# Reassigning which first-layer modulation columns are computed on TensorE rows and which on VectorE sums, with new hook positions in the first feed-forward

A Trainium2 kernel in Tile, reviewed for correctness before it was run.

## The reference

~~~python
import jax, jax.numpy as jnp
from jax import lax
import numpy as np
D_MODEL = 1024
BATCH = 1
SEQ = 512
DEPTH = 2
GRID_W = 64
CTX_LEN = 256
D_FF = 2752
N_MOD = 9
EPS = 1e-6
D_FOURIER = D_MODEL // 2
FOURIER_CH = 128
FOURIER_GROUPS = D_FOURIER // FOURIER_CH
D_SGU = D_MODEL // 2
SGU_CH = 128
SGU_GROUPS = D_SGU // SGU_CH
CHUNK = 128
HEAD_DIM = 128
N_HEADS = D_MODEL // HEAD_DIM
N_KV_HEADS = 2
GROUP = N_HEADS // N_KV_HEADS
ROPE_AXIS_DIM = HEAD_DIM // 2
ROPE_THETA = 10000.0
Q_BLOCK = 128
kernel_name = "hybrid_fnet_gmlp_gqa_dit_prefix"
def rms_norm(x, g):
    xf = x.astype(jnp.float32)
    y = xf * lax.rsqrt(jnp.mean(jnp.square(xf), axis=-1, keepdims=True) + EPS)
    return (y * g.astype(jnp.float32)).astype(x.dtype)
def adaln(cvec, w_mod, b_mod):
    m = jax.nn.silu(cvec) @ w_mod + b_mod
    m = m.reshape(m.shape[0], 1, N_MOD, D_MODEL)
    return [m[:, :, i] for i in range(N_MOD)]
def modulated_norm(x, g, shift, scale):
    return rms_norm(x, g) * (1 + scale) + shift
def swiglu(h, w_gu, w_down):
    gate, up = jnp.split(h @ w_gu, 2, axis=-1)
    return (jax.nn.silu(gate) * up) @ w_down
def ffn_half_step(x, mods, g, w_gu, w_down):
    shift, scale, gate = mods
    return x + 0.5 * gate * swiglu(modulated_norm(x, g, shift, scale), w_gu, w_down)
def fourier_mix(a):
    b_, n, _ = a.shape
    a4 = a.reshape(b_, n, FOURIER_GROUPS, FOURIER_CH).astype(jnp.float32)
    f = jnp.fft.fftn(a4, axes=(1, 3), norm="ortho").real
    return f.reshape(b_, n, D_FOURIER).astype(a.dtype)
def chunk_sgu(u, v, g_v, w_s, b_s):
    b_, n, _ = v.shape
    vh = rms_norm(v.reshape(b_, n, SGU_GROUPS, SGU_CH), g_v)
    vc = vh.reshape(b_, n // CHUNK, CHUNK, SGU_GROUPS, SGU_CH)
    mixed = jnp.einsum('hpq,bcqhd->bcphd', w_s, vc) + b_s.T[None, None, :, :, None]
    return u * mixed.reshape(b_, n, D_SGU)
def fourier_sgu_mixer(h, w_in, g_v, w_s, b_s, w_out):
    a, uv = jnp.split(h @ w_in, [D_FOURIER], axis=-1)
    u, v = jnp.split(jax.nn.gelu(uv), 2, axis=-1)
    out = jnp.concatenate([fourier_mix(a), chunk_sgu(u, v, g_v, w_s, b_s)], axis=-1)
    return out @ w_out
def axial_angles(rows):
    row = jnp.repeat(jnp.arange(rows, dtype=jnp.float32), GRID_W)
    col = jnp.tile(jnp.arange(GRID_W, dtype=jnp.float32), rows)
    inv_freq = ROPE_THETA ** (-jnp.arange(0, ROPE_AXIS_DIM, 2, dtype=jnp.float32) / ROPE_AXIS_DIM)
    return row[:, None] * inv_freq, col[:, None] * inv_freq
def rotate(x, ang):
    full = jnp.concatenate([ang, ang], axis=-1)[:, None, :]
    cos = jnp.cos(full).astype(x.dtype)
    sin = jnp.sin(full).astype(x.dtype)
    x1, x2 = jnp.split(x, 2, axis=-1)
    return x * cos + jnp.concatenate([-x2, x1], axis=-1) * sin
def axial_rope(x, ang_row, ang_col):
    xr, xc = jnp.split(x, 2, axis=-1)
    return jnp.concatenate([rotate(xr, ang_row), rotate(xc, ang_col)], axis=-1)
def project_kv(kv, g_k):
    b_, n, _ = kv.shape
    k, v = jnp.split(kv, 2, axis=-1)
    k = rms_norm(k.reshape(b_, n, N_KV_HEADS, HEAD_DIM), g_k)
    return k, v.reshape(b_, n, N_KV_HEADS, HEAD_DIM)
def project_q(q, g_q):
    b_, n, _ = q.shape
    return rms_norm(q.reshape(b_, n, N_HEADS, HEAD_DIM), g_q)
def gqa_attend(q, k, v):
    b_, nq = q.shape[:2]
    qg = q.reshape(b_, nq, N_KV_HEADS, GROUP, HEAD_DIM)
    s = jnp.einsum('bqkgd,bskd->bkgqs', qg, k, preferred_element_type=jnp.float32) * (HEAD_DIM ** -0.5)
    p = jax.nn.softmax(s, axis=-1).astype(v.dtype)
    o = jnp.einsum('bkgqs,bskd->bqkgd', p, v)
    return o.reshape(b_, nq, N_HEADS * HEAD_DIM)
def blocked_attention(q, k_all, v_all):
    b_, n = q.shape[:2]
    n_blk = n // Q_BLOCK
    qb = jnp.moveaxis(q.reshape(b_, n_blk, Q_BLOCK, N_HEADS, HEAD_DIM), 1, 0)
    o = lax.map(lambda qblk: gqa_attend(qblk, k_all, v_all), qb)
    return jnp.moveaxis(o, 0, 1).reshape(b_, n, N_HEADS * HEAD_DIM)
def setup_inputs(seed: int = 0) -> dict:
    key = jax.random.key(seed)
    ks = jax.random.split(key, 24)
    n_even = (DEPTH + 1) // 2
    n_odd = DEPTH // 2
    def nrm(k, shape, fan_in, s=1.0):
        return s * jax.random.normal(k, shape, jnp.float32) * (fan_in ** -0.5)
    def gain(k, shape):
        return 1.0 + 0.05 * jax.random.normal(k, shape, jnp.float32)
    return {
        "x": jax.random.normal(ks[0], (BATCH, SEQ, D_MODEL), jnp.float32),
        "c": jax.random.normal(ks[1], (BATCH, D_MODEL), jnp.float32),
        "ctx": jax.random.normal(ks[2], (BATCH, CTX_LEN, D_MODEL), jnp.float32),
        "c_ctx": jax.random.normal(ks[3], (D_MODEL,), jnp.float32),
        "w_mod": nrm(ks[4], (DEPTH, D_MODEL, N_MOD * D_MODEL), D_MODEL, 0.5),
        "b_mod": 0.02 * jax.random.normal(ks[5], (DEPTH, N_MOD * D_MODEL), jnp.float32),
        "g_ffn1": gain(ks[6], (DEPTH, D_MODEL)),
        "w_ffn1_gu": nrm(ks[7], (DEPTH, D_MODEL, 2 * D_FF), D_MODEL),
        "w_ffn1_down": nrm(ks[8], (DEPTH, D_FF, D_MODEL), D_FF),
        "g_mix": gain(ks[9], (DEPTH, D_MODEL)),
        "g_ffn2": gain(ks[10], (DEPTH, D_MODEL)),
        "w_ffn2_gu": nrm(ks[11], (DEPTH, D_MODEL, 2 * D_FF), D_MODEL),
        "w_ffn2_down": nrm(ks[12], (DEPTH, D_FF, D_MODEL), D_FF),
        "g_final": gain(ks[13], (D_MODEL,)),
        "w_in_ab": nrm(ks[14], (n_even, D_MODEL, D_FOURIER + 2 * D_SGU), D_MODEL),
        "g_v": gain(ks[15], (n_even, SGU_GROUPS, SGU_CH)),
        "w_s": nrm(ks[16], (n_even, SGU_GROUPS, CHUNK, CHUNK), CHUNK, 0.5),
        "b_s": 1.0 + 0.02 * jax.random.normal(ks[17], (n_even, SGU_GROUPS, CHUNK), jnp.float32),
        "w_out_ab": nrm(ks[18], (n_even, D_FOURIER + D_SGU, D_MODEL), D_FOURIER + D_SGU),
        "w_qkv": nrm(ks[19], (n_odd, D_MODEL, (N_HEADS + 2 * N_KV_HEADS) * HEAD_DIM), D_MODEL),
        "g_q": gain(ks[20], (n_odd, HEAD_DIM)),
        "g_k": gain(ks[21], (n_odd, HEAD_DIM)),
        "w_o": nrm(ks[22], (n_odd, N_HEADS * HEAD_DIM, D_MODEL), N_HEADS * HEAD_DIM),
    }
def reference(x, c, ctx, c_ctx, w_mod, b_mod, g_ffn1, w_ffn1_gu, w_ffn1_down, g_mix,
              g_ffn2, w_ffn2_gu, w_ffn2_down, g_final, w_in_ab, g_v, w_s, b_s, w_out_ab,
              w_qkv, g_q, g_k, w_o):
    n_tok = x.shape[1]
    ROWS = n_tok // GRID_W
    ang_row, ang_col = axial_angles(ROWS)
    q_cols = N_HEADS * HEAD_DIM
    for l in range(DEPTH):
        last = l == DEPTH - 1
        even = l % 2 == 0
        j = l // 2
        mx = adaln(c, w_mod[l], b_mod[l])
        mc = adaln(c_ctx[None], w_mod[l], b_mod[l])
        ctx_live = (not last) or (not even)
        x = ffn_half_step(x, mx[0:3], g_ffn1[l], w_ffn1_gu[l], w_ffn1_down[l])
        if ctx_live:
            ctx = ffn_half_step(ctx, mc[0:3], g_ffn1[l], w_ffn1_gu[l], w_ffn1_down[l])
        hx = modulated_norm(x, g_mix[l], mx[3], mx[4])
        if even:
            out_x = fourier_sgu_mixer(hx, w_in_ab[j], g_v[j], w_s[j], b_s[j], w_out_ab[j])
            if not last:
                hc = modulated_norm(ctx, g_mix[l], mc[3], mc[4])
                out_c = fourier_sgu_mixer(hc, w_in_ab[j], g_v[j], w_s[j], b_s[j], w_out_ab[j])
        else:
            hc = modulated_norm(ctx, g_mix[l], mc[3], mc[4])
            qkv_x = hx @ w_qkv[j]
            q_x = axial_rope(project_q(qkv_x[..., :q_cols], g_q[j]), ang_row, ang_col)
            k_x, v_x = project_kv(qkv_x[..., q_cols:], g_k[j])
            k_x = axial_rope(k_x, ang_row, ang_col)
            if last:
                k_c, v_c = project_kv(hc @ w_qkv[j][:, q_cols:], g_k[j])
            else:
                qkv_c = hc @ w_qkv[j]
                k_c, v_c = project_kv(qkv_c[..., q_cols:], g_k[j])
                q_c = project_q(qkv_c[..., :q_cols], g_q[j])
                out_c = gqa_attend(q_c, k_c, v_c) @ w_o[j]
            k_all = jnp.concatenate([k_x, k_c], axis=1)
            v_all = jnp.concatenate([v_x, v_c], axis=1)
            out_x = blocked_attention(q_x, k_all, v_all) @ w_o[j]
        x = x + mx[5] * out_x
        x = ffn_half_step(x, mx[6:9], g_ffn2[l], w_ffn2_gu[l], w_ffn2_down[l])
        if not last:
            ctx = ctx + mc[5] * out_c
            ctx = ffn_half_step(ctx, mc[6:9], g_ffn2[l], w_ffn2_gu[l], w_ffn2_down[l])
    return rms_norm(x, g_final)
_drawn_inputs = setup_inputs
def setup_inputs(seed=0):
    import zlib
    import numpy as np
    out = dict(_drawn_inputs(seed))
    spreads = {}
    factors = {'ctx': 5.036,
     'g_ffn1': 5.199,
     'g_mix': 4.412,
     'g_ffn2': 5.621,
     'g_v': 8.0,
     'b_s': 8.0,
     'g_q': 8.0,
     'g_k': 8.0}
    for name, (base, spread) in spreads.items():
        noise = np.random.default_rng([zlib.crc32(name.encode()), seed]).standard_normal(out[name].shape)
        drawn = base * np.exp(spread * noise) if base else spread * noise
        out[name] = __import__('jax').numpy.asarray(drawn.astype(out[name].dtype))
    for name, factor in factors.items():
        out[name] = (out[name] * factor).astype(out[name].dtype)
    return out
~~~

## The kernel before

This version passed the check below.

Parts that the change does not touch are left out, as marked.

~~~python
from contextlib import ExitStack, contextmanager
import concourse.bass as bass
import concourse.tile as tile
from concourse import mybir
from concourse._compat import with_exitstack
F32 = mybir.dt.float32
F32R = mybir.dt.float32r
AF = mybir.ActivationFunctionType
ALU = mybir.AluOpType
AX = mybir.AxisListType
P = 128
D = 1024
NK = D // P
SEQ = 512
CTX = 256
TOK = SEQ + CTX
DEPTH = 2
D_FF = 2752
NF = 22
HALF = 64
N_MOD = 9
EPS = 1e-6
HEADS = 8
ATT_SCALE = P ** -0.5
FSYM = 258
CHUNKS = [(0, 6), (6, 12), (12, 18), (18, 22)]
X = (0, SEQ)
HOOK = 2
HK = (-1, -1, 1, 2, 3, 4, 2, 6)
HT = (-1, 1, 2)
HC = (3, 4, 5)
ADDL = 3
STEPS = (8, 3, 2)
EARLY = 60
EVAC = 60
SOON = 100
LATE = 4
NSLOT = 37
UNIT = 1032
SLOT = 774
XA = (0, SEQ // 2)
XB = (SEQ // 2, SEQ // 2)
C = (SEQ, CTX)
@with_exitstack
def net(ctx: ExitStack, tc: tile.TileContext, a: dict, upto: int = 99):
    nc = tc.nc
    PSUM = bass.MemoryType.PSUM
    const = ctx.enter_context(tc.tile_pool(name="const", bufs=1))
    acts = ctx.enter_context(tc.tile_pool(name="acts", bufs=NSLOT))
    wraw = ctx.enter_context(tc.tile_pool(name="wraw", bufs=3))
    wsplit = ctx.enter_context(tc.tile_pool(name="wsplit", bufs=10))
    mraw = ctx.enter_context(tc.tile_pool(name="mraw", bufs=2))
    gdram = ctx.enter_context(tc.tile_pool(name="gdram", bufs=1, space=bass.MemoryType.DRAM))
    work = ctx.enter_context(tc.tile_pool(name="work", bufs=2))
    psum = {}
    @contextmanager
    def psum_pools(**kinds):
        with ExitStack() as es:
            for tag, (n, bufs) in kinds.items():
                psum[tag] = (es.enter_context(tc.tile_pool(name="ps" + tag, bufs=bufs, space=PSUM)), n)
            yield
    def ps_tile(tag):
        pool, n = psum[tag]
        return pool.tile([P, n * 512], F32, name="ps" + tag, tag=tag)
    std = dict(T0=(1, 3), T1=(1, 3), B=(1, 2))
    turn = [0]
    def change(kinds, first=1):
        pools.close()
        pools.enter_context(psum_pools(**kinds))
        turn[0] = first
    def banks():
        turn[0] ^= 1
        return [ps_tile(f"T{turn[0]}") for _ in range(3)]
    def bank():
        return ps_tile("B")
    def slot(dt=F32, nm="S"):
        return acts.tile([P, SLOT], dt, name=nm, tag="S")[:, :TOK]
    def load_const(nm):
        t = const.tile(list(a[nm].shape), F32, name=nm)
        nc.sync.dma_start(out=t, in_=a[nm])
        return t
    sc = load_const("cvec")
    ident = load_const("ident")
    xs = [const.tile([P, TOK], F32, name=f"x{d}") for d in range(NK)]
    ones = const.tile([P, P], F32, name="ones")
    nc.vector.memset(ones, 1.0 / D)
    eps = const.tile([P, 1], F32, name="eps")
    nc.vector.memset(eps, EPS)
    nc.scalar.activation(sc, sc, AF.Silu)
    mods = [[const.tile([P, N_MOD * NK], F32, name=f"mod{l}{v}") for v in range(2)] for l in range(DEPTH)]
    def f32(t):
        return t.bitcast(F32)
    def split(hi, lo, src):
        nc.scalar.copy(hi, src)
        return nc.vector.tensor_tensor(out=lo, in0=src, in1=f32(hi), op=ALU.subtract)
    def load_unit(srcs, n):
        raw = wraw.tile([P, UNIT], F32, name="raw", tag="raw")
        hi = wsplit.tile([P, UNIT], F32R, name="whi", tag="w")
        lo = wsplit.tile([P, UNIT], F32R, name="wlo", tag="w")
        rv, hv, lv = (t[:, :1024].rearrange("p (k n) -> p k n", n=n) for t in (raw, hi, lo))
        at = 0
        for src in srcs:
            kn = src.shape[1]
            nc.sync.dma_start(out=rv[:, at:at + kn], in_=src)
            at += kn
        split(hv[:, :at], lv[:, :at], rv[:, :at])
        return hv, lv
    def load_last(srcs, apart):
        kn = srcs[0].shape[1]
        raw = wraw.tile([P, UNIT], F32, name="raw", tag="raw")
        if apart:
            outs = [(slot(F32R, "dhi")[:, :kn * P], slot(F32R, "dlo")[:, :kn * P]) for _ in srcs]
        else:
            unit = [wsplit.tile([P, UNIT], F32R, name="w" + z, tag="w") for z in ("hi", "lo")]
            outs = [[t[:, z * kn * P:(z + 1) * kn * P] for t in unit] for z in range(2)]
        views = []
        for z, (src, out) in enumerate(zip(srcs, outs)):
            rv, hv, lv = (t.rearrange("p (k n) -> p k n", n=P) for t in (raw[:, z * kn * P:(z + 1) * kn * P], *out))
            nc.sync.dma_start(out=rv, in_=src)
            nc.scalar.copy(hv[:, :kn - 1], rv[:, :kn - 1])
            nc.scalar.copy(hv[0:HALF, kn - 1], rv[0:HALF, kn - 1])
            nc.gpsimd.memset(f32(hv[HALF:P, kn - 1]), 0.0)
            nc.scalar.copy(lv[:, kn - 1], rv[:, kn - 1])
            nc.vector.tensor_tensor(out=lv[:, :kn - 1], in0=rv[:, :kn - 1], in1=f32(hv[:, :kn - 1]), op=ALU.subtract)
            nc.vector.tensor_tensor(out=lv[HALF:P, kn - 1], in0=rv[HALF:P, kn - 1], in1=f32(lv[HALF:P, kn - 1]), op=ALU.subtract)
            views.append((hv, lv))
        return views
    def mm3(out, st, mv, first, last, lead=0):
        order = ((1, 0), (0, 0), (0, 1)) if lead == 0 else ((0, 1), (0, 0), (1, 0))
        for j, (x, y) in enumerate(order):
            ins = nc.tensor.matmul(out=out, lhsT=st[x], rhs=mv[y], start=first and j == 0, stop=last and j == 2)
        return ins
    def mod_load(l, cb, half):
        raws = []
        for k0 in range(0, NK, 3):
            n = min(3, NK - k0)
            t = slot(F32, "mraw0")[:, :n * 256].rearrange("p (k c) -> p k c", c=256)
            nc.sync.dma_start(out=t, in_=a["wmod"][l, cb][:, k0:k0 + n, half * 256:half * 256 + 256])
            raws += [t[:, k] for k in range(n)]
        return raws
    def mod_rows(raws):
        ps = bank()
        for j, r in enumerate(raws):
            for k in range(NK):
                nc.tensor.matmul(out=ps[0:2, j * 256:j * 256 + 256], lhsT=sc[:, k], rhs=r[k], start=k == 0, stop=k == NK - 1)
        row = work.tile([P, 512], F32, name="mrow", tag="sq")
        nc.scalar.copy(row[0:2], ps[0:2])
        return row
    def mod_cols(l, cbs, half, row):
        pt = bank()
        for t in range(4):
            nc.tensor.transpose(pt[:, 2 * t:2 * t + 2], row[0:2, t * P:(t + 1) * P], ident[0:2, 0:2])
        pv = pt[:, 0:8].rearrange("p (j t v) -> p j t v", t=2, v=2)
        for j, cb in enumerate(cbs):
            c = slice(cb * 4 + half * 2, cb * 4 + half * 2 + 2)
            for v in range(2):
                nc.vector.tensor_tensor(out=mods[l][v][:, c], in0=pv[:, j, :, v], in1=bmod[:, l, c], op=ALU.add)
    def mod_tile(l, j, vecs):
        raw = mraw.tile([P, UNIT], F32, name="mraw", tag="mraw")[:, :D]
        nc.sync.dma_start(out=raw, in_=a["wmodT"][l, j])
        for v in vecs:
            junk = work.tile([P, D], mybir.dt.bfloat16, name="sq", tag="sq")
            nc.vector.tensor_tensor_reduce(out=junk, in0=raw, in1=sb[:, v], scale=1.0, scalar=bmod[:, l, j:j + 1], op0=ALU.mult, op1=ALU.add,
                                           accum_out=mods[l][v][:, j:j + 1])
    class Background:
        def __init__(self):
            self.todo = []
        def add(self, l, cbs, vecs):
            for cb in cbs:
                self.todo += [(l, cb * 4 + t, vecs) for t in range(4)]
        def step(self, n, after):
            with tc.issue_after(after.ins):
                while n and self.todo:
                    mod_tile(*self.todo.pop(0))
                    n -= 1
    bg = Background()
    scales = {}
    def norm_scale(l, v, gi, m, upto=NK):
        if (l, v, gi) not in scales:
            scales[l, v, gi] = [const.tile([P, NK], F32, name=f"gs{l}{v}{gi}"), 0]
        t, have = scales[l, v, gi]
        if have < upto:
            nc.vector.scalar_tensor_tensor(out=t[:, have:upto], in0=mods[l][v][:, m * 8 + have:m * 8 + upto], scalar=1.0, in1=gn[:, gi, have:upto],
                                           op0=ALU.add, op1=ALU.mult)
            scales[l, v, gi][1] = upto
        return t
    def half_gate(l, v, m):
        t = const.tile([P, NK], F32, name=f"hg{l}{v}{m}")
        nc.vector.tensor_scalar(out=t, in0=mods[l][v][:, m * 8:m * 8 + 8], scalar1=0.5, scalar2=None, op0=ALU.mult)
        return t
    def rstd_newton(out, ms, r0, u):
        nc.scalar.activation(r0, ms, AF.Abs_reciprocal_sqrt, bias=eps)
        return newton(out, ms, r0, u)
    def newton(out, ms, r0, u):
        nc.vector.scalar_tensor_tensor(out=u, in0=r0, scalar=-0.5, in1=r0, op0=ALU.mult, op1=ALU.mult)
        nc.vector.scalar_tensor_tensor(out=u, in0=ms, scalar=EPS, in1=u, op0=ALU.add, op1=ALU.mult)
        return nc.vector.scalar_tensor_tensor(out=out, in0=u, scalar=1.5, in1=r0, op0=ALU.add, op1=ALU.mult)
    def early_table(src, func=AF.Abs_reciprocal_sqrt):
        t = work.tile([P, 1], F32, name="tab", tag="tab", bufs=1)
        nc.scalar.activation(t, src[:, 0:1], func, bias=eps)
    class Norm:
        def __init__(self, cols):
            self.c0, self.w = cols
            self.sum = work.tile([P, 512 if self.c0 == 0 else 256], F32, name="ssum", tag="ssumA" if self.c0 == 0 else "ssumB", bufs=1)
            self.n = 0
            self.more = []
            self.r = self.ms = None
        def add(self, d, apart=False):
            src = xs[d][:, self.c0:self.c0 + self.w]
            if self.n == 0:
                nc.scalar.activation(self.sum[:, :self.w], src, AF.Square)
            else:
                sq = work.tile([P, 512], F32, name="sq", tag="sq")
                nc.scalar.activation(sq[:, :self.w], src, AF.Square)
                if apart:
                    self.more.append(sq)
                else:
                    nc.vector.tensor_tensor(out=self.sum[:, :self.w], in0=self.sum[:, :self.w], in1=sq[:, :self.w], op=ALU.add)
            self.n += 1
        def mean(self):
            w = self.w
            self.ms = bank()[:, :w]
            parts = [self.sum, *self.more]
            for i, t in enumerate(parts):
                nc.tensor.matmul(out=self.ms, lhsT=ones, rhs=t[:, :w], start=i == 0, stop=i == len(parts) - 1)
            self.r0 = work.tile([P, 512], F32, name="sq", tag="sq")[:, :w]
            nc.scalar.activation(self.r0, self.ms, AF.Abs_reciprocal_sqrt, bias=eps)
        def root(self):
            w = self.w
            r = work.tile([P, 512 if self.c0 == 0 else 256], F32, name="rstd", tag="rstdA" if self.c0 == 0 else "rstdB", bufs=1)
# ... lines 231 to 268 left out
    def forms(i, f):
        raws = []
        for o in range(2):
            raw = mraw.tile([P, UNIT], F32, name="raw", tag="mraw") if o and i == 2 * DEPTH - 1 else wraw.tile([P, UNIT], F32, name="raw", tag="raw")
# ... lines 273 to 275 left out
        w = [wsplit.tile([P, UNIT], F32R, name="wf", tag="w") for _ in range(7)]
# ... lines 277 to 292 left out
    def moving(ts, h, hw):
        out = []
        for k in range(NK // 2):
# ... lines 296 to 303 left out
            for x in (u, v):
                pairs.append((slot(F32R, "thi"), slot(F32R, "tlo")))
                split(*(z[:, :2 * hw] for z in pairs[-1]), x[:, :2 * hw])
            one, two = (lambda p: cut(p, 0, hw)), (lambda p: cut(p, hw, hw))
            out.append([one(h[k]), one(pairs[0]), one(pairs[1]), one(h[k + NK // 2]), two(pairs[0]), two(h[k + NK // 2]), two(pairs[1])])
        return out
# ... lines 310 to 336 left out
    def ffn(l, which, st, groups, steps, first=None, last=None, after=None, pre={}, hooks={}):
# ... lines 338 to 342 left out
        def keep_g(f, gf):
            rows = P if f < NF - 1 else HALF
            gd[f] = gdram.tile([P, TOK], F32, name=f"g{f}", tag=f"g{f}")
# ... lines 346 to 460 left out
    def proj_nat(jobs, h, tiles, hooks={}, beside=()):
        nb = tiles // 2
        pss = [banks()[:nb] for _ in jobs]
        at = lambda j, t: pss[j][t % nb][:, (t // nb) * 256:(t // nb) * 256 + 256]
        outer = nb if len(jobs) > 1 else 0
        order = [(j, t, k) for k in range(NK) for j in range(len(jobs)) for t in range(outer)]
# ... lines 467 to 480 left out
    def keep(dt=F32):
        return mraw.tile([P, UNIT], dt, name="keep", tag="mraw")
# ... lines 483 to 485 left out
    def small(nm, n):
        return work.tile([P, n], F32, name=nm, tag=nm, bufs=1)
    def mean_sq(out, src, tiles):
        junk = (slot(F32, "junk") if tiles > 4 else work.tile([P, 512], F32, name="sq", tag="sq"))[:, :tiles * P]
        nc.scalar.activation(junk, src, AF.Square, scale=P ** -0.5)
        nc.vector.tensor_reduce(out=out, in_=junk.rearrange("p (t c) -> p t c", c=P), op=ALU.add, axis=AX.X)
    def table(nm, n, pool, tag, size, at=None, **kw):
        t = pool.tile([P, size], F32R, name=nm, tag=tag, **kw)
# ... lines 494 to 496 left out
    def mixer0(h, hooks, st):
# ... lines 498 to 526 left out
        def sgu(hd):
            pss = [bank()[:, :384] for _ in range(2)]
            half = lambda t, z: t[:, z * 384:z * 384 + 384]
            for z in range(2):
                mm3(pss[z], (wshi[:, hd], wslo[:, hd]), [half(t, z) for t in vt[hd]], True, True, 1)
# ... lines 532 to 557 left out
        bg.step(8, done)
        part = lambda f, hd: lambda: f(hd)
        u_proj(1, [part(sgu, 0), part(sgu, 1)])
        tx = [[table("tx_hi", 1032, mraw, "mraw", UNIT, at=z) for z in range(2)]]
# ... lines 562 to 566 left out
        css = [[cc[:, 256 * z + s * P:256 * z + s * P + P] for z in range(2)] for s in range(2)]
        tab = lambda s, t: [tx[z][t // 2][:, (t % 2) * 516 + s * FSYM:(t % 2) * 516 + (s + 1) * FSYM] for z in range(2)]
        tabc = lambda t: [tcx[:, z * 516 + t * FSYM:z * 516 + (t + 1) * FSYM] for z in range(2)]
        cs = {}
        def dft_tokens(g):
# ... lines 572 to 577 left out
            cs[g] = [acts.tile([P, SLOT], F32R, name="cs", tag="S")[:, :3 * FSYM] for _ in range(2)]
            for z in (1, 0, 2):
                split(*cut(cs[g], z * FSYM, FSYM), ps[z])
        def dft_channels(g):
# ... lines 582 to 587 left out
            q = work.tile([P, 512], F32, name="fq", tag="sq")
# ... lines 589 to 604 left out
        def final():
            dft_channels(3)
        return (lambda k: feats[order[k]]), final
    def attention(h, hooks):
        misc = const.tile([P, 384], F32, name="amisc")
# ... lines 610 to 625 left out
        def rope_apply(src, z):
            c_, s_ = rope[z + "cos"], rope[z + "sin"]
            tmp = work.tile([P, 512], F32, name="rt", tag="sq")
# ... lines 629 to 665 left out
                nc.tensor.transpose(pss[t // 3][:, t % 3 * P:(t % 3 + 1) * P], kn[g][:, t * P:(t + 1) * P], ident)
            for z in range(2):
                split(*cut(kT[g], z * 384, 384), pss[z][:, :384])
        qns = {}
        def q_proj(qp, beside=()):
            c0 = qp * 8
            def evac(ps, g, b):
                if b == 0:
                    qns[qp * 2 + g] = slot(F32, "qn")[:, :512]
                nc.scalar.copy(like_ps(qns[qp * 2 + g], 4)[:, :, b], ps)
            proj_nat([(load_nat(a["wqkv"][2 + qp]), evac)], h, 4, beside=beside)
            for g in range(2):
                mean_sq(qss[:, c0 + g * 4:c0 + g * 4 + 4], qns[qp * 2 + g], 4)
            r = slice(c0, c0 + 8)
            rstd_newton(qscale[:, r], qss[:, r], u1[:, r], u2[:, r])
            nc.vector.tensor_scalar(out=qscale[:, r], in0=qscale[:, r], scalar1=ATT_SCALE, scalar2=None, op0=ALU.mult)
        def post_q(hd):
            qr = qns[hd]
            rope_apply(qr, "q")
            for t in range(4):
                qt = qr[:, t * P:(t + 1) * P]
                nc.scalar.activation(qt, qt, AF.Copy, scale=qscale[:, hd * 4 + t:hd * 4 + t + 1])
        feats, qs, soft, parts = {}, {}, {}, {}
        def turn_q(hd):
            qs[hd] = (slot(F32R, "qhi"), slot(F32R, "qlo"))
            ps = bank()
            for t in range(4):
                nc.tensor.transpose(ps[:, t * P:(t + 1) * P], qns[hd][:, t * P:(t + 1) * P], ident)
            split(*cut(qs[hd], *X), ps)
        def scores(hd, half):
            st = work.tile([P, 8], F32, name="st", tag="st", bufs=3)
            pts = []
            for tt in range(2):
                t = half * 2 + tt
                ps = ps_tile("A")
                for k0, n in (X, C):
                    mm3(ps[:, k0:k0 + n], cut(qs[hd], t * P, P), cut(kT[hd // 4], k0, n), True, True)
                one = lambda z: st[:, 4 * tt + z:4 * tt + z + 1]
                nc.vector.tensor_reduce(out=one(0), in_=ps[:, :TOK], op=ALU.max, axis=AX.X, negate=True)
                pt = slot(F32, "pt")
                nc.scalar.activation(pt, ps[:, :TOK], AF.Exp, bias=one(0), accum_out=one(2))
                nc.vector.reciprocal(out=one(3), in_=one(2))
                if tt == 0:
                    nc.vector.tensor_scalar(out=pt, in0=pt, scalar1=one(3), scalar2=None, op0=ALU.mult)
                else:
                    nc.scalar.activation(pt, pt, AF.Copy, scale=one(3))
                pts.append(pt)
            soft[hd, half] = pts
        def turn_p(hd, half):
            pts = soft.pop((hd, half))
            parts[hd, half] = []
            for kp in range(3):
                if kp != 1:
                    unit = [wsplit.tile([P, UNIT], F32R, name="p" + z, tag="w") for z in ("hi", "lo")]
                hi, lo = (t[:, kp % 2 * 512:kp % 2 * 512 + 512] for t in unit)
                ps = bank()
                for kk in range(2):
                    k = kp * 2 + kk
                    for tt in range(2):
                        nc.tensor.transpose(ps[:, kk * 256 + tt * P:kk * 256 + (tt + 1) * P], pts[tt][:, k * P:(k + 1) * P], ident)
                split(hi, lo, ps)
                parts[hd, half] += [(hi[:, kk * 256:kk * 256 + 256], lo[:, kk * 256:kk * 256 + 256]) for kk in range(2)]
        def values(hd, half):
            if half == 0:
                feats[hd] = (slot(F32R, "ohi"), slot(F32R, "olo"))
            po = bank()
            for k, p in enumerate(parts.pop((hd, half))):
                mm3(po[:, :256], cut(vn[hd // 4], k * P, P), p, k == 0, k == 5)
            split(*cut(feats[hd], half * 256, 256), po[:, :256])
        part = lambda f, *z: lambda: f(*z)
        q_proj(0)
        rope_k(0)
        rope_k(1)
        q_proj(1, [part(turn_k, 0)])
        post_q(0)
        post_q(1)
        q_proj(2, [part(turn_q, 0)])
        post_q(2)
        q_proj(3, [part(turn_q, 1)])
        early_table(qscale[:, 31:32], AF.Exp)
        change(dict(A=(2, 2), B=(1, 4)))
        seq = [(hd, half) for hd in range(HEADS) for half in range(2)]
        n = len(seq)
        later = {-2: part(turn_k, 1), **{2 * hd - 5: part(post_q, hd) for hd in range(3, HEADS)}}
        for j in range(-2, n):
            if j + 2 < n:
                scores(*seq[j + 2])
            if j >= 0 and j % 2 == 0 and j // 2 + 2 < HEADS:
                turn_q(j // 2 + 2)
            if 0 <= j + 1 < n:
                turn_p(*seq[j + 1])
            if j in later:
                later[j]()
            if j >= 0:
                values(*seq[j])
        change(std)
        return [feats[hd] for hd in range(HEADS)]
    def sh(l, v, m):
        return mods[l][v][:, m * 8:m * 8 + 8]
    class Stage:
        def __init__(self, l, gi, m, groups, func=AF.Silu):
            self.l, self.gi, self.m, self.func = l, gi, m, func
            self.norms = [Norm(g) for g in groups]
            self.h = {}
            self.ts = {} if gi in (0, 1, 4, 5) else None
            self.hooks = {HOOK: self.late}
            self.made = 0
        def passed(self, gi, dp, left):
            x, c = self.norms
            if (gi, dp) == (0, 0):
                for n in self.norms:
                    norm_scale(self.l, int(n.c0 >= SEQ), self.gi, self.m + 1)
            if gi == 0 or left > ADDL:
                for d in (dp * 2 + 1, dp * 2):
                    self.norms[gi].add(d)
            if (gi, dp) == (0, 1):
                early_table(x.sum)
            if left <= 3 and x.n == NK and x.ms is None:
                x.mean()
            elif x.ms is not None and x.r is None:
                with tc.high_priority(offset=SOON):
                    x.root()
            if left <= 2 and x.r is not None and self.made < STEPS[left]:
                self.make(x, self.made, STEPS[left])
                self.made = STEPS[left]
        def late(self):
            c = self.norms[1]
            for d in range(c.n, NK):
                c.add(d)
            c.rstd()
            if self.func:
                early_table(c.r0, self.func)
            self.make(c)
        def make(self, n, d0=0, d1=NK):
            v = int(n.c0 >= SEQ)
            self.last = normalise(n, self.h, norm_scale(self.l, v, self.gi, self.m + 1, d1), sh(self.l, v, self.m), d0, d1, self.ts)
    def behind(norm):
        es = ExitStack()
        es.enter_context(tc.issue_after(norm.dve.ins))
        es.enter_context(tc.issue_after(norm.act.ins))
        return es
    both = [X, C]
    pools = ctx.enter_context(ExitStack())
    pools.enter_context(psum_pools(**std))
    raws = {}
    def mods_load(half, blocks):
        for cb in blocks:
            raws[cb, half] = mod_load(0, cb, half)
    rows = {}
    def mods_rows(half, blocks):
        rows[blocks, half] = mod_rows([raws[cb, half] for cb in blocks])
    def mods_make(half, blocks, d0):
        mod_cols(0, blocks, half, rows[blocks, half])
        st.make(st.norms[0], d0, d0 + 2)
    kept = {}
    def turned_load(d0):
        for j in (d0, d0 + 1, NK + d0, NK + d0 + 1):
            kept[j] = [slot(F32, "mraw1")[:, :512] for _ in range(2)]
            for z, t in enumerate(kept[j]):
                nc.sync.dma_start(out=t, in_=a["wmodT"][0, j][:, z * 512:z * 512 + 512])
    def turned(d0, v):
        with tc.issue_after(st.last.ins):
            turned_sums(d0, v)
        if v == 0:
            st.make(st.norms[0], d0, d0 + 2)
    def ctx_sums():
        with behind(st.norms[0]):
            for d in range(NK):
                st.norms[1].add(d)
    def turned_sums(d0, v):
        for j in (d0, d0 + 1, NK + d0, NK + d0 + 1):
            for z, t in enumerate(kept[j]):
                junk = work.tile([P, D], mybir.dt.bfloat16, name="sq", tag="sq")[:, :512]
                out = mods[0][v][:, j:j + 1]
                nc.vector.tensor_tensor_reduce(out=junk, in0=t, in1=sb[:, v, z * 512:z * 512 + 512], scale=1.0, scalar=out if z else bmod[:, 0, j:j + 1],
                                               op0=ALU.mult, op1=ALU.add, accum_out=out)
    sb = const.tile([P, 2, D], F32, name="sb")
    for v in range(2):
        ps = banks()
        for z in range(2):
            diag = slot(F32, "diag")[:, :512].rearrange("p (k n) -> p k n", n=P)
            nc.vector.tensor_tensor(out=diag, in0=ident[:, None, :].to_broadcast([P, 4, P]), in1=sc[:, 4 * z:4 * z + 4, v:v + 1].to_broadcast([P, 4, P]), op=ALU.mult)
            nc.tensor.matmul(out=ps[z], lhsT=ones, rhs=diag, start=True, stop=True)
            nc.scalar.activation(sb[:, v, z * 512:z * 512 + 512], ps[z], AF.Copy, scale=float(D))
    st = Stage(0, 0, 0, both)
    for d in range(NK):
        nc.sync.dma_start(out=xs[d][:, :SEQ], in_=a["xT"][d][:, :SEQ])
        st.norms[0].add(d)
    mods_load(0, (0, 2))
    bmod = load_const("bmod")
    gn = load_const("gnorm")
    st.norms[0].rstd()
    mods_rows(0, (0, 2))
    mods_make(0, (0, 2), 0)
    pre = {0: load_gu(0, 0), 1: load_gu(0, 1)}
    turned_load(2)
    mods_load(0, (1, 3))
    mods_load(1, (1, 3))
    for d in range(NK):
        nc.sync.dma_start(out=xs[d][:, SEQ:], in_=a["xT"][d][:, SEQ:])
    bs = load_const("bs")
    hooks = {}
    for k, f in ((HT[0], lambda: turned(2, 0)),
                 (HK[2], lambda: mods_rows(0, (1, 3))),
                 (HK[3], lambda: mods_make(0, (1, 3), 4)),
                 (HK[4], lambda: mods_rows(1, (1, 3))),
                 (HK[5], lambda: mods_make(1, (1, 3), 6)),
                 (HC[0], lambda: turned(2, 1)),
                 (HK[6], ctx_sums),
                 (HK[7], st.late)):
        hooks.setdefault(k, []).append(f)
    for f in hooks.pop(-1, []):
        f()
    hooks = {k: lambda fs=fs: [f() for f in fs] for k, fs in hooks.items()}
    bg.add(0, range(4, 18), (0, 1))
    nxt = Stage(0, 2, 3, both, AF.Gelu_apprx_tanh)
    ffn(0, 0, st, both, (1, 2), pre=pre, after=nxt, hooks=hooks)
    if upto >= 1:
        st = nxt
        feats, final = mixer0(st.h, st.hooks, st)
        nxt = Stage(0, 4, 6, both)
        out_proj("wout", feats, both, [sh(0, 0, 5), sh(0, 1, 5)], nxt, final)
    if upto >= 2:
        st = nxt
        bg.add(1, range(0, 10), (0, 1))
        bg.add(1, range(10, 18), (0,))
        nxt = Stage(1, 1, 0, both)
        ffn(0, 1, st, both, (1, 2), after=nxt, hooks=st.hooks)
    if upto >= 3:
        st = nxt
        nxt = Stage(1, 3, 3, both, None)
        ffn(1, 0, st, both, (1, 4), after=nxt, hooks=st.hooks)
    if upto >= 4:
        st = nxt
        feats = attention(st.h, st.hooks)
        nxt = Stage(1, 5, 6, [XA, XB])
        out_proj("wo", lambda k: feats[k], [XA, XB], [sh(1, 0, 5)], nxt)
    if upto >= 5:
        st = nxt
        class Final:
            def __init__(self):
                self.norms = [Norm(XA), Norm(XB)]
                self.t = [[], []]
            def passed(self, gi, dp, left):
                n = self.norms[gi]
                t = slot(F32, "ot")[:, :2 * n.w].rearrange("p (d c) -> p d c", d=2)
                for d in (dp * 2 + 1, dp * 2):
                    n.add(d, left == 0)
                for d in (dp * 2 + 1, dp * 2):
                    nc.scalar.activation(t[:, d % 2], xs[d][:, n.c0:n.c0 + n.w], AF.Copy, scale=gn[:, 6, d:d + 1])
                self.t[gi].append(t)
                if (gi, dp) == (0, 1):
                    early_table(n.sum)
                if left == 3:
                    self.norms[0].mean()
                elif left == 2:
                    self.norms[0].root()
                elif left == 0:
                    n.rstd()
                    for gi in range(2):
                        self.out(gi)
            def out(self, gi):
                n = self.norms[gi]
                for dp, t in enumerate(self.t[gi]):
                    nc.vector.tensor_tensor(out=t, in0=t, in1=n.r[:, None, :n.w].to_broadcast([P, 2, n.w]), op=ALU.mult)
                    nc.sync.dma_start(out=a["outT"][2 * dp * P:(2 * dp + 2) * P, n.c0:n.c0 + n.w].rearrange("(d p) c -> p d c", p=P), in_=t)
        ffn(1, 1, st, [X], (0, 0), first=[XA, XB], last=[XA, XB], after=Final(), hooks=st.hooks)
    if upto < 6:
        for d in range(NK):
            nc.sync.dma_start(out=a["outT"][d * P:(d + 1) * P], in_=xs[d][:, :512])
def tables():
    import numpy as np
    def parts(t):
        t = np.asarray(t, np.float64)
        bits = t.astype(np.float32).view(np.uint32).astype(np.uint64)
        bits = ((bits + 0x7FF + ((bits >> 12) & 1)) >> 12) << 12
        hi = bits.astype(np.uint32).view(np.float32)
        return hi, (t - hi).astype(np.float32)
    out = {}
    k = np.arange(P)
    ang = 2 * np.pi * np.outer(k, k) / P
    out["ccs"] = np.concatenate(parts(np.concatenate([np.cos(ang), np.sin(ang)], 1)), 1)
    n, m = np.arange(SEQ), np.arange(FSYM)
    ang = 2 * np.pi * ((n[:, None] * m[None]) % SEQ) / SEQ
    t = np.concatenate([np.cos(ang), np.sin(ang)], 1) / np.sqrt(SEQ * P)
    t = t.reshape(2, 2, P, 2 * FSYM).transpose(0, 2, 1, 3).reshape(2, P, 4 * FSYM)
    out["tx_hi"], out["tx_lo"] = parts(t)
    n = np.arange(CTX)
    ang = 2 * np.pi * ((n[:, None] * n[None, :129]) % CTX) / CTX
    t = np.concatenate([np.cos(ang), np.sin(ang[:, 1:128]), np.zeros((CTX, 2))], 1) / np.sqrt(CTX * P)
    out["tc"] = np.concatenate(parts(t.reshape(2, P, FSYM).transpose(1, 0, 2).reshape(P, 2 * FSYM)), 1)
    inv = np.float32(10000.0) ** (-np.arange(0, 64, 2, dtype=np.float32) / np.float32(64))
    tok = np.arange(SEQ)
    row = (tok // 64).astype(np.float32)[:, None] * inv.astype(np.float32)
    col = (tok % 64).astype(np.float32)[:, None] * inv.astype(np.float32)
    ang = np.concatenate([row, row, col, col], 1).astype(np.float64)
    sgn = np.tile(np.repeat([-1.0, 1.0], 32), 2)
    lay = lambda t: np.ascontiguousarray(t.astype(np.float32).reshape(4, P, P).transpose(1, 0, 2))
    out["rcos"], out["rsin"] = lay(np.cos(ang)), lay(np.sin(ang) * sgn)
    out["ident"] = np.eye(P, dtype=np.float32)
    return out
def layout(i):
    import numpy as np
    i = {n: np.asarray(v) for n, v in i.items()}
    o = {}
    cols = lambda v: v.reshape(-1, NK, P).transpose(2, 0, 1)
    o["cvec"] = cols(np.stack([i["c"][0], i["c_ctx"]])).transpose(0, 2, 1)
    o["xT"] = np.concatenate([i["x"][0].T, i["ctx"][0].T], 1).reshape(NK, P, TOK)
    o["bmod"] = i["b_mod"].reshape(DEPTH, N_MOD * NK, P).transpose(2, 0, 1)
    o["gnorm"] = cols(np.concatenate([i["g_ffn1"], i["g_mix"], i["g_ffn2"], i["g_final"][None]]))
    o["wmod"] = i["w_mod"][:1].reshape(1, NK, P, 18, 512)[..., :4, :].transpose(0, 3, 2, 1, 4)
    o["wmodT"] = i["w_mod"].transpose(0, 2, 1).reshape(DEPTH, N_MOD * NK, P, D)
    gu = np.stack([i["w_ffn1_gu"], i["w_ffn2_gu"]], 1).reshape(DEPTH * 2, NK, P, 2, D_FF)
    full = (NF - 1) * P
    o["wgu"] = gu[..., :full].reshape(DEPTH * 2, NK, P, 2, NF - 1, P).transpose(0, 4, 3, 2, 1, 5)
    o["wgut"] = gu[:, :, :, ::-1, full:].transpose(0, 2, 1, 3, 4).reshape(DEPTH * 2, P, NK, P)
    dn = np.stack([i["w_ffn1_down"], i["w_ffn2_down"]], 1).reshape(DEPTH * 2, D_FF, D)
    dn = np.concatenate([dn, dn[:, full:]], 1)
    o["wdn"] = dn.reshape(DEPTH * 2, NF, P, NK, P).transpose(0, 3, 2, 1, 4)
    tiles = lambda w, n: w.reshape(NK, P, -1, n).transpose(2, 1, 0, 3)
    ab = i["w_in_ab"][0]
    o["wab"] = tiles(ab, 256)
    o["wout"] = tiles(np.concatenate([i["w_out_ab"][0][512:], i["w_out_ab"][0][:512]]), P)
    o["wqkv"] = tiles(i["w_qkv"][0], 256)[[4, 5, 0, 1, 2, 3]]
    o["wo"] = tiles(i["w_o"][0], P)
    o["wsT"] = i["w_s"][0].transpose(2, 0, 1)
    o["gv"] = i["g_v"].reshape(512)
    o["bs"] = i["b_s"][0].T
    o["gq"] = i["g_q"].reshape(P)
    o["gk"] = i["g_k"].reshape(P)
    o.update(tables())
    return {n: np.ascontiguousarray(v) for n, v in o.items()}
def kernel(**inputs):
    import numpy as np
    import concourse.bacc as bacc
    from concourse.bass_utils import run_bass_kernel_spmd
    nc = bacc.Bacc("TRN2", target_bir_lowering=False, num_devices=1, dynamic_dma_scratch_size=2048)
    arrays = layout(inputs)
    aps = {n: nc.dram_tensor(n, v.shape, mybir.dt.from_np(v.dtype), kind="ExternalInput").ap() for n, v in arrays.items()}
    aps["outT"] = nc.dram_tensor("outT", (D, SEQ), F32, kind="ExternalOutput").ap()
    with tile.TileContext(nc) as tc:
        net(tc, aps)
    r = run_bass_kernel_spmd(nc, [arrays], core_ids=[0])
    return np.ascontiguousarray(r.results[0]["outT"].T).reshape(1, SEQ, D)
~~~

## The change

The first layer's shift and scale vectors are produced in pairs of 128-column blocks just before the first feed-forward consumes them. The change computes blocks 2 and 3 with TensorE row products from `wmod` and moves the VectorE path over the transposed weights, `turned`, to blocks 4 and 5. The hooks are spread over the first matmul steps, so nothing has to run at hook -1 and the first products can start sooner.

~~~diff
--- before.py
+++ after.py
@@ -25,9 +25,9 @@
 FSYM = 258
 CHUNKS = [(0, 6), (6, 12), (12, 18), (18, 22)]
 X = (0, SEQ)
 HOOK = 2
-HK = (-1, -1, 1, 2, 3, 4, 2, 6)
+HK = (1, 2, 1, 2, 4, 5, 2, 6)
 HT = (-1, 1, 2)
 HC = (3, 4, 5)
 ADDL = 3
 STEPS = (8, 3, 2)
@@ -857,21 +857,21 @@
     st.norms[0].rstd()
     mods_rows(0, (0, 2))
     mods_make(0, (0, 2), 0)
     pre = {0: load_gu(0, 0), 1: load_gu(0, 1)}
-    turned_load(2)
-    mods_load(0, (1, 3))
+    mods_load(1, (0, 2))
+    turned_load(4)
     mods_load(1, (1, 3))
     for d in range(NK):
         nc.sync.dma_start(out=xs[d][:, SEQ:], in_=a["xT"][d][:, SEQ:])
     bs = load_const("bs")
     hooks = {}
-    for k, f in ((HT[0], lambda: turned(2, 0)),
-                 (HK[2], lambda: mods_rows(0, (1, 3))),
-                 (HK[3], lambda: mods_make(0, (1, 3), 4)),
+    for k, f in ((HK[0], lambda: mods_rows(1, (0, 2))),
+                 (HK[1], lambda: mods_make(1, (0, 2), 2)),
+                 (HT[1], lambda: turned(4, 0)),
                  (HK[4], lambda: mods_rows(1, (1, 3))),
                  (HK[5], lambda: mods_make(1, (1, 3), 6)),
-                 (HC[0], lambda: turned(2, 1)),
+                 (HC[1], lambda: turned(4, 1)),
                  (HK[6], ctx_sums),
                  (HK[7], st.late)):
         hooks.setdefault(k, []).append(f)
     for f in hooks.pop(-1, []):
~~~

## The check

The check is the build for the chip, then a run in the instruction-level simulator with its race detector on. The run must end, and the outputs must be finite and agree with the reference within bounds. The ways it can end:

A. it passes
B. a data race: two accesses to the same memory (SBUF, PSUM or DRAM) that nothing orders, a PSUM bank conflict among them
C. a semaphore race: a wait that different increments can meet, or an increment or clear that is not ordered with a wait and can change what the wait sees
D. deadlock or hang: instructions wait on each other for ever, whether the build finds the cycle, the simulator stops, or the run times out
E. NaN or inf turns up in an output or on the way
F. wrong values: finite, but they differ from the reference by more than the check allows
G. a read of memory that was never written or still holds another tile's data, or an access out of bounds
H. the build refuses the kernel: no space, an operand or instruction that the hardware rules do not allow, or a check of the builder such as low-precision accumulation
I. the chip stops the program with an error

## The review, before the run

**Coverage.** `wmod` block `cb`, half `half` gives columns `cb*4 + half*2` and the next one.
- `(0,(0,2))` gives d 0-1 and `(1,(0,2))` gives d 2-3.
- `turned_load(4)` takes j = 4, 5, 12, 13, which is d 4-5.
- `(1,(1,3))` gives d 6-7.

All eight shift and all eight scale columns are produced once for both vectors. The `raws`, `rows` and `kept` keys match their loads.

**Hook order after the change.**
- Hook 1: `mods_rows(1,(0,2))`, then `turned(4, 0)`.
- Hook 2: `mods_make(1,(0,2),2)`, then `ctx_sums`.
- Hook 4: `mods_rows(1,(1,3))`, then `turned(4, 1)`.
- Hook 5: `mods_make(1,(1,3),6)`.
- Hook 6: `st.late`.

Hook 1 must run before hook 2, because `mods_make` reads `rows[...]`, which `mods_rows` sets. The old version relied on the same order.

**Norm scale, the least trusted place.** `norm_scale` keeps only a high-water mark `have` and fills `t[:, have:upto]` from `mods[l][v][:, m * 8 + have:m * 8 + upto]`. It therefore assumes blocks arrive in ascending order. The old sequence of `upto` values was 2, 4, 6, 8.

The new sequence is 2, 6, 4, 8:
- After `mods_make(0,(0,2),0)`, `have` = 2.
- At hook 1, `turned(4, 0)` writes `mods[0][0]` columns 4, 5, 12, 13 and calls `st.make(st.norms[0], 4, 6)`. `norm_scale(..., upto=6)` then reads mods columns 10 to 13 and writes `t[:, 2:6]`.
- Columns 10 and 11 are the scale for d 2-3. Their only writer is `mod_cols` inside hook 2's `mods_make`, which comes later in code order.
- At hook 2, `st.make(..., 2, 4)` finds `have` = 6, so `have < upto` is false and the columns are never recomputed.

Dependency tracking gives the later write a write-after-read wait on the early read. This is deterministic and not a race. `mods[0][0]` is its own `const` tile with `bufs=1`, and nothing has written columns 10-11. The simulator supplies NaN there, so `(NaN + 1) * gn` puts NaN in `gs` columns 2-3. From there it reaches `h[2]` and `h[3]` and every product that contracts over d.

The shift side is safe: `sh` is a direct view, and columns 2-3 are written by `mod_cols` before `make(2, 4)`. The context vector is safe too: `late` calls `norm_scale` at hook 6 with `upto=8`, after all v = 1 writes at hooks 2, 4 and 5.

**Slots.** The loads hold 6 + 8 + 6 = 20 `S` slots, as before. `h[0]` and `h[1]` presumably add 4 (hi and lo), giving 24 of 37. Hook 1 frees 6. The `turned` tiles live one hook longer. With h 0-5 (12), the `turned` tiles (8), the last rows (6) and perhaps 8 derived tiles, the count is about 34, which is tight but fits.

**`sq` tag, two buffers.** `row` from hook 1 holds one buffer until the transposes of hook 2. The eight `junk` tiles of `turned(4, 0)` can cycle through the other. The old version had the same pattern at hooks 3-4. A deadlock would need `normalise` to hold two `sq` tiles at once, and that code is not shown.

**PSUM.** `mods_rows` and `mod_cols` each take one `B` bank and evacuate it as before. The two 256-column groups in the row bank run one after the other. By the Trainium skill's PSUM page, a later group's `start` clears written-bits but not data, so the finished group survives.

**Hook keys.** -1 and 3 are now absent, and 5 was absent before, so missing keys are tolerated. Whether `h[2]` at hook 2 is early enough depends on the unseen part of `ffn`.

**Which check sees it.** The fault is a read of never-written columns. Since those bytes are NaN-filled and belong to no earlier tile, it should surface as a non-finite value at the scale computation or downstream. A report naming the unwritten read itself is the close alternative.

Chances: A 3%, B 1%, C 1%, D 3%, E 49%, F 2%, G 38%, H 3%, I 0%.
Forecast: E

## The result

The version read memory that it had not written, or went out of bounds.

~~~text
RuntimeError: Attempt to read data for sbuf tensor mod00_92 (id: 18) accessed memory that's partially uninitialized
~~~

## The repair

A later version passed the same check. Against the failing version:

~~~diff
--- before.py
+++ after.py
@@ -826,18 +826,21 @@
     def turned(d0, v):
         with tc.issue_after(st.last.ins):
             turned_sums(d0, v)
         if v == 0:
             st.make(st.norms[0], d0, d0 + 2)
     def ctx_sums():
         with behind(st.norms[0]):
             for d in range(NK):
                 st.norms[1].add(d)
+    def early_sums(d0):
+        with tc.issue_after(st.last.ins):
+            turned_sums(d0, 0)
     def turned_sums(d0, v):
         for j in (d0, d0 + 1, NK + d0, NK + d0 + 1):
             for z, t in enumerate(kept[j]):
                 junk = work.tile([P, D], mybir.dt.bfloat16, name="sq", tag="sq")[:, :512]
                 out = mods[0][v][:, j:j + 1]
                 nc.vector.tensor_tensor_reduce(out=junk, in0=t, in1=sb[:, v, z * 512:z * 512 + 512], scale=1.0, scalar=out if z else bmod[:, 0, j:j + 1],
                                                op0=ALU.mult, op1=ALU.add, accum_out=out)
     sb = const.tile([P, 2, D], F32, name="sb")
     for v in range(2):
@@ -861,19 +864,20 @@
     mods_load(1, (0, 2))
     turned_load(4)
     mods_load(1, (1, 3))
     for d in range(NK):
         nc.sync.dma_start(out=xs[d][:, SEQ:], in_=a["xT"][d][:, SEQ:])
     bs = load_const("bs")
     hooks = {}
     for k, f in ((HK[0], lambda: mods_rows(1, (0, 2))),
                  (HK[1], lambda: mods_make(1, (0, 2), 2)),
-                 (HT[1], lambda: turned(4, 0)),
+                 (1, lambda: early_sums(4)),
+                 (3, lambda: st.make(st.norms[0], 4, 6)),
                  (HK[4], lambda: mods_rows(1, (1, 3))),
                  (HK[5], lambda: mods_make(1, (1, 3), 6)),
                  (HC[1], lambda: turned(4, 1)),
                  (HK[6], ctx_sums),
                  (HK[7], st.late)):
         hooks.setdefault(k, []).append(f)
     for f in hooks.pop(-1, []):
         f()
     hooks = {k: lambda fs=fs: [f() for f in fs] for k, fs in hooks.items()}
~~~

## Which parts matter

Each of these was run through the same check:

- only the part of the repair at lines 835 to 835 (from `def turned_sums(d0, v):`) of the failing version: read memory that it had not written, or went out of bounds, as before

## Why

The fault is an ordering assumption in `norm_scale` that the new hook order breaks. `norm_scale` remembers only how many columns it has made (`have`). When asked for more, it reads every column from there on: `in0=mods[l][v][:, m * 8 + have:m * 8 + upto]`. That is right only if every column from `have` up to `upto` has been written by then. Here each pair is written just before its own request, so the requests must arrive in ascending order of `d`.

**Order of events for the x vector** (l = 0, v = 0, m = 1, so the scale columns are 8 to 15 of `mods[0][0]`):
- Before the hooks, `mods_make(0, (0, 2), 0)` writes columns 0-1 and 8-9, then asks for `upto` = 2. `have` becomes 2.
- Hook 1 runs `mods_rows(1, (0, 2))`, then `turned(4, 0)` (`HT[1]` is 1). `turned_sums(4, 0)` writes columns 4, 5, 12 and 13. `st.make(st.norms[0], 4, 6)` then asks for `upto` = 6, so columns 8+2 to 8+5, that is 10 to 13, are read.
- The only writer of columns 10 and 11 is `mod_cols` with `half` = 1 and `cb` = 2 (2*4 + 2 = 10). It is called by `mods_make(1, (0, 2), 2)` at hook 2, later in code order.

So two of the four columns read had not yet been written and two had. This fits the tool's "accessed memory that's partially uninitialized" on `mod00_92`, a tile named `mod00` in the code, which is `mods[0][0]`. The suffix is not explained by anything shown.

The earlier version placed the pairs in ascending order: `turned(2, 0)` ran at hook -1, then `mods_make(..., 4)` at hook 2 and `mods_make(..., 6)` at hook 4. The `upto` values were 2, 4, 6, 8. The failing version gives 2, 6, 4, 8, and its request for 4 would also be skipped because `have` is already 6.

**The repair.** Two hook lines replace `(HT[1], lambda: turned(4, 0))`:
- `(1, lambda: early_sums(4))` does only the sums at hook 1.
- `(3, lambda: st.make(st.norms[0], 4, 6))` makes the scale and normalises after hook 2.

The sequence is then 2 before the hooks, 4 at hook 2, 6 at hook 3 and 8 at hook 5. Each request reads only columns already written. This cures the cause: every scale column is computed from real data, once. The cure is the move of this `make` from hook 1 to hook 3, which takes both lines: the second performs it there. The first keeps the sums where they were and drops the `make` that `turned` performs when `v == 0`.

The new function `early_sums` has the same body as the `issue_after` part of `turned`, with `v` fixed at 0. Defined alone and never called, it changes nothing, and the run of that part alone failed as before. It is needed only because the hook line calls it.

By the same reasoning, keeping `turned(4, 0)` whole and moving it to hook 3 would also restore the ascending order. That smaller change is not run. Making `norm_scale` compute exactly the requested columns would remove the assumption itself; that is also not run.

The runs do not isolate the hook lines from each other, and the message names the tile but not the instruction or columns. The body of `normalise` is left out above, so another read of the tile there is not excluded by the text. The shift columns for d 4-5 are written before the `make` at hook 1, and in code order the repair moves nothing but this `make`.

## On a chip

Yes, by the code: a chip would compute the scale for d 2 and 3 from whatever the unwritten columns hold, and the later request for `upto` = 4 would not recompute it because `have` is already 6. The x values of those two blocks would be scaled wrongly, without any error from this code. What the unwritten SBUF bytes hold on a chip is not shown.

## The review in hindsight

The review named the cause exactly: the high-water mark in `norm_scale`, the sequence 2, 6, 4, 8, and the read of columns 10 and 11 before `mod_cols` writes them at hook 2. It also saw that `have < upto` then blocks any recomputation.

It chose the wrong letter. The step was "it should surface as a non-finite value at the scale computation or downstream", drawn from the fact that the bytes are NaN-filled. That assumed the run continues past the read until a value is inspected, without asking which event comes first. The uninitialised read precedes every value made from it, and in this run the simulator reported an uninitialised read, naming the tile. The review did note that "A report naming the unwritten read itself is the close alternative" and gave it 38 percent. The trace it had already made, a single operand covering two unwritten and two written columns, describes a read of memory that was not written.

## What to carry to other kernels

When producers of parts of a vector are reordered, check every consumer that keeps a high-water mark or fills "from where it stopped": write out the sequence of requests and, for each, the range read and its last writer. A producer that writes only its own columns does not license a consumer to read the gap before them. When the traced fault is a read that covers unwritten columns, weigh first that this simulator may report the read itself, as it did here with "partially uninitialized" on a partly written operand, before any later NaN. An operand with no written byte was not run.
